# A change to a kernel

A Trainium2 kernel in raw Bass. Each change is traced through the code before it is run; then its result is given, and at the end why.

## The inputs

From the reference program:

~~~python
D_MODEL = 1024
BATCH = 1
SEQ = 512
DEPTH = 2
GRID_W = 64
CTX_LEN = 256
EPS = 1e-6
F32 = jnp.float32
A_HEADS = 4
A_HEAD_DIM = 64
A_WIDTH = A_HEADS * A_HEAD_DIM
A_CHUNK = 128
B_HEADS = 8
B_NOPE = 64
B_ROPE = 32
B_QK = B_NOPE + B_ROPE
B_V = 64
B_WIDTH = B_HEADS * B_V
B_Q_RANK = 256
B_KV_RANK = 128
B_QBLOCK = 128
ROPE_THETA = 10000.0
C_HEADS = 4
C_DK = 64
C_DV = 64
C_KWIDTH = C_HEADS * C_DK
C_WIDTH = C_HEADS * C_DV
C_CHUNK = 64
D_MIX = A_WIDTH + B_WIDTH + C_WIDTH
IN_SPLITS = (A_WIDTH, A_WIDTH, B_Q_RANK, B_KV_RANK, B_ROPE, C_KWIDTH, C_KWIDTH, C_KWIDTH, C_WIDTH, C_WIDTH)
D_IN = sum(IN_SPLITS)
SPLIT_IDX = tuple(sum(IN_SPLITS[:i + 1]) for i in range(len(IN_SPLITS) - 1))
P_HEADS = 8
P_KEY_DIM = 256
P_N_KEYS = 128
P_N_EXPERTS = P_N_KEYS * P_N_KEYS
P_TOPK = 16
P_TOKEN_BLOCK = 128
kernel_name = 'hybrid_dit_gmlp_mla_hgrn2_peer'
_drawn_inputs = setup_inputs
def setup_inputs(seed: int = 0) -> dict:
    key = jax.random.key(seed)
    ks = jax.random.split(key, 26)
    def nrm(k, shape, scale=1.0):
        return jax.random.normal(k, shape, dtype=F32) * scale
    def gain(k, shape):
        return 1.0 + 0.02 * jax.random.normal(k, shape, dtype=F32)
    return {
        'x': nrm(ks[0], (BATCH, SEQ, D_MODEL)),
        'c': nrm(ks[1], (BATCH, D_MODEL)),
        'ctx': nrm(ks[2], (BATCH, CTX_LEN, D_MODEL)),
        'c_ctx': nrm(ks[3], (D_MODEL,)),
        'ln1_w': gain(ks[4], (DEPTH, D_MODEL)),
        'ln2_w': gain(ks[5], (DEPTH, D_MODEL)),
        'w_mod': nrm(ks[6], (DEPTH, D_MODEL, 6 * D_MODEL), 0.5 * D_MODEL ** -0.5),
        'b_mod': nrm(ks[7], (DEPTH, 6 * D_MODEL), 0.02),
        'w_in': nrm(ks[8], (DEPTH, D_MODEL, D_IN), D_MODEL ** -0.5),
        'w_out': nrm(ks[9], (DEPTH, D_MIX, D_MODEL), D_MIX ** -0.5),
        'a_norm_w': gain(ks[10], (DEPTH, A_WIDTH)),
        'a_w_s': nrm(ks[11], (DEPTH, A_HEADS, A_CHUNK, A_CHUNK), A_CHUNK ** -0.5),
        'a_b_s': gain(ks[12], (DEPTH, A_HEADS, A_CHUNK)),
        'b_q_norm_w': gain(ks[13], (DEPTH, B_Q_RANK)),
        'b_w_uq': nrm(ks[14], (DEPTH, B_Q_RANK, B_HEADS * B_QK), B_Q_RANK ** -0.5),
        'b_kv_norm_w': gain(ks[15], (DEPTH, B_KV_RANK)),
        'b_w_ukv': nrm(ks[16], (DEPTH, B_KV_RANK, B_HEADS * (B_NOPE + B_V)), B_KV_RANK ** -0.5),
        'b_q_head_norm_w': gain(ks[17], (DEPTH, B_QK)),
        'b_k_head_norm_w': gain(ks[18], (DEPTH, B_QK)),
        'c_lb_logits': nrm(ks[19], (DEPTH, 2, C_KWIDTH)),
        'c_out_norm_w': gain(ks[20], (DEPTH, C_DV)),
        'p_w_q': nrm(ks[21], (DEPTH, D_MODEL, P_HEADS * P_KEY_DIM), D_MODEL ** -0.5),
        'p_sub_keys': nrm(ks[22], (DEPTH, P_HEADS, 2, P_N_KEYS, P_KEY_DIM // 2), (P_KEY_DIM // 2) ** -0.5),
        'p_u': nrm(ks[23], (DEPTH, P_N_EXPERTS, D_MODEL), D_MODEL ** -0.5),
        'p_v': nrm(ks[24], (DEPTH, P_N_EXPERTS, D_MODEL), 1.0),
    }
def setup_inputs(seed=0):
    import zlib
    import numpy as np
    out = dict(_drawn_inputs(seed))
    spreads = {}
    factors = {'a_norm_w': 2.968,
     'a_b_s': 3.076,
     'b_q_norm_w': 7.634,
     'b_kv_norm_w': 4.848,
     'b_q_head_norm_w': 7.867,
     'b_k_head_norm_w': 6.51,
     'c_out_norm_w': 3.658}
    for name, (base, spread) in spreads.items():
        noise = np.random.default_rng([zlib.crc32(name.encode()), seed]).standard_normal(out[name].shape)
        drawn = base * np.exp(spread * noise) if base else spread * noise
        out[name] = __import__('jax').numpy.asarray(drawn.astype(out[name].dtype))
    for name, factor in factors.items():
        out[name] = (out[name] * factor).astype(out[name].dtype)
    return out
~~~

## The kernel

This version passes the check below. Parts that the changes do not touch are left out, as marked.

~~~python
from collections import defaultdict
from contextlib import ExitStack
import numpy as np
import concourse.bass as bass
from concourse import mybir
P = 128
DEPTH = 2
D = 1024
KD = D // P
NCTX, NLAT = 256, 512
T = NCTX + NLAT
NTT = T // P
# ... lines 13 to 21 left out
BH, BN, BR, BV = 8, 64, 32, 64
# ... lines 23 to 31 left out
MOD_OWN, MOD_NEXT = (32, 16), (24, 8)
# ... lines 33 to 35 left out
MOD_CALLS = ((0, 1, 2, 3), (0, 2))
MOD_AFTER = ((9, 5, 5, 5), (4, 2, 2))
HELD_AT = 14
IN_TILES, OUT_TILES, WQ_TILES, EXPERT_TILES = 18, 8, 16, 256
# ... lines 40 to 46 left out
RAW, SPLIT = 4, 4
# ... lines 48 to 50 left out
MIX_ORDER = (0, 1, 6, 7, 2, 3, 4, 5)
MIX_AT = {BH - 2: (0, 4), BH - 1: (4, 7)}
# ... lines 53 to 76 left out
class Counts:
# ... lines 78 to 80 left out
    def at(self, sem, count):
        return count if self.i is None else self.i * self.rate[sem] + count
    def upto(self, sem, k=1):
        self.n[sem] += k
        return self.at(sem, self.n[sem])
    def bank(self, sem):
        return self.n[sem] % 4
    def enter(self, i, rate):
        self.i, self.rate, self.entry = i, rate, dict(self.n)
    def leave(self, count):
        for sem in list(self.n):
            gained = self.n[sem] - self.entry.get(sem, 0)
            assert not gained or gained == self.rate.get(sem), (sem, gained, self.rate.get(sem))
            self.n[sem] = self.entry.get(sem, 0) + count * gained
        self.i = None
def build_program(nc, mod_pairs, mod_tiles, tiles, x_in, consts, params, bmod, cond, cond_rows, arow, aws, bw, keys, lblog, rope, expert_pairs, rows0, rows1, gates, out):
# ... lines 97 to 119 left out
    hi_done = semaphore("hi_done")
    lo_done = semaphore("lo_done")
    tile_passed = semaphore("tile_passed")
    psum_V_full = semaphore("psum_V_full")
    psum_V_free = semaphore("psum_V_free")
    psum_A_full = semaphore("psum_A_full")
    psum_A_free = semaphore("psum_A_free")
# ... lines 127 to 181 left out
    pt_ready = semaphore("pt_ready")
    pt_used = semaphore("pt_used")
    acc_free = semaphore("acc_free")
# ... lines 185 to 189 left out
    x_ready = semaphore("x_ready")
# ... lines 191 to 216 left out
    split_hi = place("split_hi", [P, SPLIT, KD, P], F32R)
    split_lo = place("split_lo", [P, SPLIT, KD, P], F32R)
    HB = at[0]
    h_hi = place("h_hi", [P, KD, T], F32R)
    h_lo = place("h_lo", [P, KD, T], F32R)
# ... lines 222 to 229 left out
    small = place("small", [P, 160])
# ... lines 231 to 336 left out
    for l in range(DEPTH):
        n, at_r = DENSE[l][1], 0
        for bufs, name, shape, dt in ((W_hi, "W_hi", [P, 2, n], F32R), (W_lo, "W_lo", [P, 2, n], F32R),
                                      (gel, "gel", [P, 2, n], F32), (g_in, "g_in", [P, 2, n // TB, 4 * TB], F32),
                                      (rows, "rows", [P, RINGS[l], 2 * D], F32)):
            bufs.append(in_r("%s%d" % (name, l), at_r, shape, dt))
            at_r += int(np.prod(shape[1:])) * 4
        assert at_r <= 67328
    psV = nc.alloc_psum_tensor("psV", [P, 4, 512], F32)
    psA = nc.alloc_psum_tensor("psA", [P, 4, 512], F32)
    def resident(q):
        return psV[:, q] if q < 4 else psA[:, q - 3]
    def y_bank(j, c):
        return psV[:, 0] if j == 2 else psA[:, 2 * j + c]
    IN0 = [l * LAYER_TILES for l in range(DEPTH)]
    OUT0 = [n + IN_TILES for n in IN0]
    WQ0 = [n + OUT_TILES for n in OUT0]
    EX0 = [n + WQ_TILES for n in WQ0]
# ... lines 355 to 364 left out
    def tile_row(n):
        l, t = divmod(n, LAYER_TILES)
        assert t < PLAIN_TILES
# ... lines 368 to 373 left out
    def _(pe):
        seen = Counts()
        tile_n = [0]
        passed = [0]
        fresh = [None]
        def mm(out_, lhsT, rhs, start, stop, last=False):
            ins = nc.tensor.matmul(out_, lhsT, rhs, start=start, stop=stop)
            if passed[0] and not last:
                ins.then_inc(tile_passed, passed[0])
                passed[0] = 0
            return ins
        def next_tile():
            n = tile_n[0]
            tile_n[0] += 1
            pe.wait_ge(hi_done, seen.upto(hi_done))
            pe.wait_ge(lo_done, seen.upto(lo_done))
            return n % SPLIT
        def three(out_, a_hi, a_lo, b_hi, b_lo, start, stop):
            mm(out_, a_hi, b_hi, start, False)
            mm(out_, a_hi, b_lo, False, False)
            return mm(out_, a_lo, b_hi, False, stop, last=stop)
        def feature_tile(ring, segs, banks=2):
            w = next_tile()
            ps, full, free = (psA, psum_A_full, psum_A_free) if ring == "A" else (psV, psum_V_full, psum_V_free)
            f = seen.bank(free)
            pe.wait_ge(free, seen.upto(free, banks))
            order, ready = fresh[0] or (range(KD), None)
            fresh[0] = None
            for b, (s, n, _) in enumerate(segs):
                for i, c in enumerate(order):
                    if b == 0 and ready is not None:
                        pe.wait_ge(ready, seen.upto(ready))
                    ins = three(ps[:, f + b, 0:n], split_hi[:, w, c], split_lo[:, w, c],
# ... lines 407 to 412 stand in the diff
            for s, n, _ in segs:
                f = seen.bank(psum_A_free)
                pe.wait_ge(psum_A_free, seen.upto(psum_A_free, 2))
                for t in range(n // P):
                    tok = slice(s + t * P, s + (t + 1) * P)
                    for c in range(KD):
                        ins = three(psA[:, f + t // 2, t % 2 * 2 * P:(t % 2 + 1) * 2 * P], h_hi[:, c, tok], h_lo[:, c, tok],
                                    split_hi[:, w:w + 2, c], split_lo[:, w:w + 2, c], c == 0, c == KD - 1)
                ins.then_inc(psum_A_full, 2)
            passed[0] += 2
        def sum_rows(segs, matrix, src, steps=1, rows=P):
            f = seen.bank(psum_A_free)
            pe.wait_ge(psum_A_free, seen.upto(psum_A_free, 2))
            for b, (s, n, _) in enumerate(segs):
# ... lines 427 to 430 left out
        def modulation():
            f = seen.bank(psum_V_free)
            pe.wait_ge(psum_V_free, seen.upto(psum_V_free, 4))
            for m in range(PE_SLOTS):
                pe.wait_ge(mod_landed[m], seen.upto(mod_landed[m], 16))
                for j in range(2):
                    for c in range(KD):
                        ins = nc.tensor.matmul(psV[:, f, 4 * m + 2 * j:4 * m + 2 * j + 2], mod_w[m][:, j, c], c_raw[:, c],
                                               start=c == 0, stop=c == KD - 1)
            ins.then_inc(psum_V_full, 4)
        def sum_squares(f, k, segs):
            pe.wait_ge(sq_ready, seen.upto(sq_ready))
            for b, (s, n, _) in enumerate(segs):
                ins = mm(psA[:, f + b, 0:n], ones, sq[:, k % 2, s:s + n], k == 0, k == KD - 1, last=b == len(segs) - 1)
            if k < KD - 2:
                ins.then_inc(sq_used, 1)
            if k == KD - 1:
                ins.then_inc(psum_A_full, 2)
        def norm(l):
            f = seen.bank(psum_A_free)
            pe.wait_ge(psum_A_free, seen.upto(psum_A_free, 2))
            for k in range(KD):
                sum_squares(f, k, segs_of(l, True))
            fresh[0] = (range(KD), h_ready)
# ... lines 455 to 459 left out
        def in_projection(l):
            own, both = segs_of(l, False), segs_of(l, True)
            for p in range(IN_TILES):
                if p in (4, 8):
                    token_pair(own if p == 4 else both)
                    if p == 8:
                        pe.wait_ge(bsq_ready, seen.upto(bsq_ready))
                        sum_rows(own, ones, lambda k: krx[:, k], 2)
                elif HELD_AT <= p < HELD_AT + 2:
# ... lines 469 to 475 stand in the diff
                        sum_rows(both, ones, lambda k: krx[:, 1])
        def gated_mlp(l):
            segs = segs_of(l, False)
            pe.wait_ge(vn_ready, seen.upto(vn_ready))
            pe.wait_ge(aw_landed, seen.upto(aw_landed, 48))
            for hp in range(2):
                f = seen.bank(psum_V_free)
                pe.wait_ge(psum_V_free, seen.upto(psum_V_free, 2))
                for b, (s, n, _) in enumerate(segs):
                    for t in range(n // P):
                        tt = s // P + t
                        for hd in range(2):
                            h = 2 * hp + hd
                            ins = mm(psV[64 * hd:64 * hd + 64, f + b, t * P:(t + 1) * P], av[:, tt, 64 * h:64 * h + 64],
                                     a_wsT[:, h], True, True, last=hd == 1)
                ins.then_inc(psum_V_full, 2)
        def hgrn(l):
            own = segs_of(l, False)
            for n in range(IN0[l], OUT0[l]):
# ... lines 495 to 504 left out
            for i in range(NTT - 1):
                f = seen.bank(psum_V_free)
                pe.wait_ge(psum_V_free, seen.upto(psum_V_free, 2))
                for d in range(2):
                    c = (chunk_f, chunk_b)[d][i]
                    for t in range(2):
                        dt = 2 * d + t
                        ins = mm(psV[:, f, dt * P:(dt + 1) * P], khT[:, c, dt], ci[:, c, t * P:(t + 1) * P],
                                 True, True, last=dt == 3)
                ins.then_inc(psum_V_full, 2)
            pe.wait_ge(qexp_ready, seen.upto(qexp_ready))
            pe.wait_ge(state_ready, seen.upto(state_ready))
            def scores(u):
# ... lines 518 to 520 left out
                f = seen.bank(psum_V_free)
                pe.wait_ge(psum_V_free, seen.upto(psum_V_free, 2))
                for hd in range(2):
                    r = slice(64 * hd, 64 * hd + 64)
                    for half in range(2):
# ... lines 526 to 528 left out
                        for li in range(1, NLB):
                            mm(psV[hs, f + hd, (li - 1) * 64:li * 64], lvl[r, 0, li, hs], lvl[r, 1, li, hs], True, True)
                        mm(psV[hs, f + hd, 384:448], kk_sum[r, hp, cs], cq[r, hp, cs], True, True)
                        ins = mm(psV[hs, f + hd, 448:512], lvl[r, 0, 0, hs], lvl[r, 1, 0, other], True, True,
                                 last=hd == 1 and half == 1)
                ins.then_inc(psum_V_full, 2)
            def output(u, fo):
# ... lines 536 to 552 left out
                if end:
                    ins.then_inc(psum_A_full, 2)
                    pe.wait_ge(psum_A_full, seen.n[psum_A_free])
                    out_full[l].append(seen.n[psum_A_free])
# ... lines 557 to 561 left out
            pe.wait_ge(psum_V_full, seen.n[psum_V_free])
# ... lines 563 to 571 left out
        def attention(l):
            own, both = segs_of(l, False), segs_of(l, True)
# ... lines 574 to 604 left out
            def max_rows(h):
# ... lines 606 to 608 left out
                for b, (s, n, _) in enumerate(own):
                    for q in range(n // P):
                        c = NEGMAX + 4 * b + q
                        ins = mm(psA[BQK:BQK + 1, f + b, q * P:(q + 1) * P], small[:, c:c + 1], ident, True, True, last=True)
# ... lines 613 to 621 left out
            def values(h, s, n, j, halves_):
                slot, pairs = seen.n[pt_used] % PT_SLOTS, (NTT if s else NCTX // P) // 2
                for b in halves_:
                    if b == 0:
                        pe.wait_ge(pt_ready, seen.upto(pt_ready))
                    ins = mm(psV[:, 0 if s else 1, 0:n], vt[:, 2 * j + b, h // 2, h % 2 * BV:h % 2 * BV + 2 * BV], pt[:, slot, b, 0:n],
# ... lines 628 to 631 left out
            for b in range(RAW):
                seen.n[raw_landed[b]] += 16 * MOD_OWN[l] // RAW
            pe.wait_ge(psum_V_free, seen.n[psum_V_free] + 4)
# ... lines 635 to 644 left out
            for h in range(-1, BH):
                now, after, later = h >= 0, h + 1 < BH, h + 2 < BH
# ... lines 647 to 652 left out
                if now:
                    if h == 0:
                        pe.wait_ge(v_ready, seen.upto(v_ready))
                    pe.wait_ge(acc_free, seen.upto(acc_free))
# ... lines 657 to 682 left out
                elif context:
# ... lines 684 to 689 left out
                if now:
                    values(h, *last, (1,))
        def out_projection(l):
            segs = segs_of(l, False)
# ... lines 694 to 703 stand in the diff
            segs = segs_of(l, False)
            pe.wait_ge(keys_landed, seen.upto(keys_landed, 16))
            def score(t):
                pe.wait_ge(q_ready, seen.upto(q_ready))
                f = seen.bank(psum_V_free)
                pe.wait_ge(psum_V_free, seen.upto(psum_V_free, 2))
                for b, (s, n, _) in enumerate(segs):
                    for j in range(n // P):
# ... lines 712 to 721 stand in the diff
                pe.wait_ge(psum_A_free, seen.upto(psum_A_free, 2))
                for p0 in range(0, P, count):
                    for k in range(KD):
                        o_ = psA[p0:p0 + count, f + k // 4, (k % 4) * P:(k % 4 + 1) * P]
                        mm(o_, h_hi[:, k, t0:t0 + count].bitcast(F32), ident, True, False)
                        ins = mm(o_, h_lo[:, k, t0:t0 + count].bitcast(F32), ident, False, True, last=True)
                ins.then_inc(psum_A_full, 2)
            f = seen.bank(psum_V_free)
            pe.wait_ge(psum_V_free, seen.upto(psum_V_free, 2))
            for n in range(OUT0[l], EX0[l]):
                seen.n[raw_landed[n % RAW]] += 16
            mod_bank, mod_done = f, [0]
            def modulate(count):
                for i in range(mod_done[0], mod_done[0] + count):
                    mod_tile(psV[:, mod_bank, 2 * i:2 * i + 2], (EX0[l] + i) % RAW)
                mod_done[0] += count
            s0, n0 = DENSE[l]
            for i, tt in enumerate(range(s0 // P, (s0 + n0) // P)):
# ... lines 740 to 748 left out
            pe.sem_inc(psum_V_full, 2)
            for n in range(EX0[l], EX0[l] + EXPERT_TILES, 2):
                seen.n[raw_landed[n % RAW]] += 16
        def build_gates(l):
            tb0, tb1 = gate_blocks(l)
            assert not passed[0]
            with pe.Fori(0, (tb1 - tb0) // 2) as i:
                seen.enter(i, {oh_ready: 2 * GROUPS, oh_first: 2 * GROUPS, oh_last: GROUPS, psum_A_free: 2 * GROUPS})
# ... lines 757 to 770 left out
        def experts(l):
            s0, n = DENSE[l]
            tok = slice(s0, s0 + n)
            def apply_u(w):
                pe.wait_ge(gelu_ready, seen.at(gelu_ready, seen.n[gelu_ready] + 2))
                seen.n[gelu_ready] += 1
                for k in range(KD):
                    ins = three(psA[:, 0, 0:n], split_hi[:, w, k], split_lo[:, w, k],
                                h_hi[:, k, tok], h_lo[:, k, tok], k == 0, k == KD - 1)
                ins.then_inc(u_full, 1)
                passed[0] += 1
            pieces = RESIDENT[l]
            def apply_v(w, c, part, first=False, end=False):
                for i in part:
                    k, a, b, q, c0 = pieces[i]
                    closing = all(p[3] != q for p in pieces[i + 1:])
                    ins = three(resident(q)[:, c0:c0 + b - a], split_hi[:, w, k], split_lo[:, w, k], W_hi[l][:, c, a:b],
# ... lines 788 to 790 left out
            def cycled(w0, w1):
                k = CYCLED[l]
                pe.wait_ge(gelu_ready, seen.at(gelu_ready, seen.n[gelu_ready] + 2))
                for c, w in enumerate((w0, w1)):
                    ins = three(psA[:, 0, 0:n], split_hi[:, w, k], split_lo[:, w, k], W_hi[l][:, c], W_lo[l][:, c],
                                c == 0, c == 1)
                ins.then_inc(cycled_full, 1)
            def superblock(first=False, end=False):
                if not end:
                    u0 = next_tile()
                    if not first and CYCLED[l] is not None:
# ... lines 802 to 823 left out
            pe.wait_ge(psum_V_free, seen.n[psum_V_free] + 4)
# ... lines 825 to 851 left out
        pe.sem_inc(acc_free, 1)
        pe.sem_inc(psum_V_free, 4)
# ... lines 854 to 865 left out
        pe.wait_ge(psum_V_full, seen.n[psum_V_free])
    @block.sync
    def _(sp):
        seen = Counts()
# ... lines 870 to 939 left out
    def _(pool):
        seen = Counts()
# ... lines 942 to 953 left out
        for l in range(DEPTH):
# ... lines 955 to 968 left out
            def first_one_hots(i, last):
                for g in range(2 * GROUPS):
# ... lines 971 to 975 left out
                    elif g < 2 * GROUPS - 1:
# ... lines 977 to 982 left out
            with pool.Fori(0, steps) as i:
                seen.enter(i, {oh_passed: 2 * GROUPS, pool_chain: 2 * GROUPS})
# ... lines 985 to 1014 left out
            pool.wait_ge(x_ready, 3 + 2 * l)
# ... lines 1016 to 1020 left out
    def _(act):
        seen = Counts()
        seen.n[psum_A_free] = 4
        A = nc.scalar.activation
        splits = [0]
        def split_to(end):
            while splits[0] < end:
                n = splits[0]
                splits[0] += 1
                if n % LAYER_TILES < PLAIN_TILES or n % 2 == 0:
                    act.wait_ge(raw_landed[n % RAW], seen.upto(raw_landed[n % RAW], 16))
                if n >= SPLIT:
                    act.wait_ge(tile_passed, seen.at(tile_passed, n - SPLIT + 1))
                A(split_hi[:, n % SPLIT].rearrange("p k n -> p (k n)"), raw[:, n % RAW, :], ACT.Copy).then_inc(hi_done, 1)
                act.wait_ge(hi_done, seen.upto(hi_done))
# ... lines 1036 to 1041 left out
            act.wait_ge(sq_ready, seen.upto(sq_ready))
        def norm(l, which):
            segs = segs_of(l, which == 0)
            t0 = segs[-1][0]
# ... lines 1046 to 1051 stand in the diff
                ins = A(root[:, s:s + n], psA[:, f + b, 0:n], ACT.Ln, bias=EPS_COL, scale=1.0 / D)
            ins.then_inc(psum_A_free, 2)
            act.wait_ge(psum_A_free, seen.upto(psum_A_free, 2))
            A(root[:, t0:T], root[:, t0:T], ACT.Exp, scale=-0.5).then_inc(root_ready, 1)
            act.wait_ge(root_ready, seen.upto(root_ready))
            for k in range(KD):
                act.wait_ge(tmp_ready, seen.upto(tmp_ready))
                for s, n, j in segs:
                    shift = mod[:, l * 48 + which * 24 + k, j:j + 1]
# ... lines 1061 to 1068 stand in the diff
                ins = A(dst[rows, s:s + n], psA[src_rows, f + b, 0:n], fn, **kw)
            return ins
        def token_values(dst, segs):
            for s, n, _ in segs:
# ... lines 1073 to 1076 left out
        def in_projection(l):
            own = segs_of(l, False)
            both = segs_of(l, True)
            for p in range(IN_TILES):
                split_to(min(IN0[l] + p + 4, OUT0[l]))
                if p in (4, 8):
                    token_values(av if p == 4 else ci, own if p == 4 else both)
# ... lines 1084 to 1097 left out
                if p < 4:
                    copy_pair(f, both, ACT.Sigmoid, lf[:, p])
                    ins = copy_pair(f, both, ACT.Sigmoid, kk[:, p], scale=-1.0)
                elif p < 8:
                    ins = copy_pair(f, own, ACT.Copy, bq[:, p - 6])
                elif p == 13:
                    act.wait_ge(bn_ready, seen.upto(bn_ready))
                    copy_pair(f, both, ACT.Copy, krx[:, 0], slice(64, 96))
                    ins = copy_pair(f, both, ACT.Copy, krx[:, 1], slice(64, 96), slice(96, 128))
                elif p == 10:
                    ins = copy_pair(f, both, ACT.Copy, bkv[:])
# ... lines 1109 to 1116 left out
                elif p == 10:
                    A(krx[:, 1], bkv[:], ACT.Square).then_inc(bsq_ready, 1)
                    act.wait_ge(bsq_ready, seen.upto(bsq_ready))
                elif p == 11:
                    latent_root(1, both, 128)
                if p == 3:
                    act.sem_inc(gate_raw, 1)
                    act.wait_ge(f_ready, seen.upto(f_ready))
                    A(lf[:], lf[:], ACT.Ln).then_inc(logf_ready, 1)
                    act.wait_ge(logf_ready, seen.upto(logf_ready))
            banks = []
            for t in range(2):
                banks.append(seen.bank(psum_A_full))
# ... lines 1130 to 1133 left out
            for t in range(2):
                f, full = held[l][2 * t:2 * t + 2]
                act.wait_ge(psum_V_full, full)
                for b, (s, n, _) in enumerate(own):
                    ins = A(cg[:, t, s:s + n], psV[:, f + b, 0:n], ACT.Silu)
                ins.then_inc(psum_V_free, 2)
                act.wait_ge(psum_V_free, full + 4)
            act.sem_inc(proj_ready, 1)
        def latent_root(j, segs, width):
# ... lines 1143 to 1145 left out
            for b, (s, n, _) in enumerate(segs):
                ins = A(krx[:, j, s:s + n], psA[:, f + b, 0:n], ACT.Ln, bias=EPS_COL, scale=1.0 / width)
# ... lines 1148 to 1151 left out
        def value_root():
            act.wait_ge(a_sums, seen.upto(a_sums))
            A(small[:, 24:48], small[:, 0:24], ACT.Ln, bias=EPS_COL, scale=1.0 / 64).then_inc(act_chain, 1)
            act.wait_ge(act_chain, seen.upto(act_chain))
            A(small[:, 24:48], small[:, 24:48], ACT.Exp, scale=-0.5).then_inc(a_root, 1)
# ... lines 1157 to 1186 left out
        def attention(l):
            own, both = segs_of(l, False), segs_of(l, True)
# ... lines 1189 to 1212 left out
            def roots(hp=None):
# ... lines 1214 to 1225 left out
                if hp is not None:
# ... lines 1227 to 1230 left out
                    for b, (s, n, _) in enumerate(own):
                        ins = A(o_rt[:, s:s + n], psA[:, f + b, 0:n], ACT.Ln, bias=EPS_COL, scale=1.0 / 64)
# ... lines 1233 to 1237 left out
                if hp is not None:
# ... lines 1239 to 1252 left out
            def max_row(h):
                f = seen.bank(psum_A_full)
                act.wait_ge(psum_A_full, seen.upto(psum_A_full, 2))
                for b, (s, n, _) in enumerate(own):
# ... lines 1257 to 1260 left out
            def take_out(h):
                r = slice(64 * (h % 2), 64 * (h % 2) + 64)
                others = slice(64 - 64 * (h % 2), 128 - 64 * (h % 2))
                if h % 2 == 0 and h >= 4:
                    act.wait_ge(pair_divided, l * BH // 2 + h // 2 - 1)
                act.wait_ge(pt_used, pairs_before + (h + 1) * PT_PAIRS[l] // BH)
                for b, (s, n, _) in enumerate(own):
                    A(sums[r, h // 2 % 2, s:s + n], psV[others, b, 0:n], ACT.Copy)
                    ins = A(mixF[r, 2 + h // 2, s:s + n], psV[r, b, 0:n], ACT.Copy)
                ins.then_inc(acc_free, 1)
                act.wait_ge(acc_free, 2 + l * BH + h)
# ... lines 1272 to 1286 left out
            for h in range(-1, BH):
                now, after, later = h >= 0, h + 1 < BH, h + 2 < BH
# ... lines 1289 to 1300 left out
                if h in (0, 1):
                    A(o_sq[:, t0:T], mixF[:, 6 + h, t0:T], ACT.Square).then_inc(osq_ready, 1)
                    act.wait_ge(osq_ready, seen.upto(osq_ready))
                if later:
# ... lines 1305 to 1320 stand in the diff
                A(h_hi[:, k, T0[0]:T], mixF[:, k, T0[0]:T], ACT.Copy).then_inc(mix_ready, 1)
                act.wait_ge(mix_ready, seen.upto(mix_ready))
        def route(l):
            segs = segs_of(l, False)
            for t in range(WQ_TILES):
                split_to(min(WQ0[l] + t + 3, EX0[l]))
# ... lines 1327 to 1351 left out
            split_to(EX0[l] + 2)
        def build_gates(l):
# ... lines 1354 to 1383 left out
            with act.Fori(0, rounds - 1) as i:
                seen.enter(i, {psum_A_full: 2 * GROUPS, psum_A_free: 2 * GROUPS, oh_distance: GROUPS, oh_last: GROUPS,
# ... lines 1386 to 1389 left out
        def experts(l):
# ... lines 1391 to 1417 left out
            split_to(EX0[l] + 4)
            for c in range(2):
                gelu(c, 0)
                split_to(EX0[l] + 5 + c)
                high(c, 0)
            spread = ((1, 1, 1, 1, 1), (0, 1, 1, 0, 1))[l]
            for s in range(NSUPER):
                base = EX0[l] + 4 * s + 6
                for c in range(2):
# ... lines 1427 to 1429 left out
                    split_to(min(base + c + 1, end))
                    weigh(spread[1] if c == 0 else 0)
                for c in range(2):
                    split_to(min(base + c + 3, end))
# ... lines 1434 to 1436 left out
            assert unit[0] == UNITS[l]
            split_to(min(EX0[l] + EXPERT_TILES + 2, N_TILES))
# ... lines 1439 to 1441 left out
        EPS_COL, EPS96_COL = small[:, 150:151], small[:, 151:152]
# ... lines 1443 to 1452 left out
        for l in range(DEPTH):
            T0[0] = segs_of(l, False)[-1][0]
            act.wait_ge(x_ready, seen.upto(x_ready))
            act.wait_ge(x_landed, 16 * KD)
            norm(l, 0)
            in_projection(l)
            hgrn(l)
            attention(l)
            for t in range(OUT_TILES):
# ... lines 1462 to 1468 stand in the diff
            experts(l)
    @block.vector
    def _(dve):
        seen = Counts()
        seen.n[psum_V_free] = 4
        V = nc.vector
        splits = [0]
        def split_one():
# ... lines 1477 to 1483 left out
            V.tensor_tensor(split_lo[:, n % SPLIT].rearrange("p k n -> p (k n)"), raw[:, n % RAW, :],
                            split_hi[:, n % SPLIT].rearrange("p k n -> p (k n)").bitcast(F32), ALU.subtract).then_inc(lo_done, 1)
            dve.wait_ge(lo_done, seen.upto(lo_done))
        def split_to(end):
            while splits[0] < end:
                split_one()
        def norm(l, which):
            segs = segs_of(l, which == 0)
            t0 = segs[-1][0]
            dve.wait_ge(root_ready, seen.upto(root_ready))
            def lo(k):
                dve.wait_ge(hhi_ready, seen.upto(hhi_ready))
                for s, n, j in segs:
                    shift = mod[:, l * 48 + which * 24 + k, j:j + 1]
                    ins = V.scalar_tensor_tensor(h_lo[:, k, s:s + n], tmp[:, k % 2, s:s + n], shift,
                                                 h_hi[:, k, s:s + n].bitcast(F32), ALU.add, ALU.subtract)
# ... lines 1500 to 1507 stand in the diff
                ins.then_inc(tmp_ready, 1)
                dve.wait_ge(tmp_ready, seen.upto(tmp_ready))
                if k:
# ... lines 1511 to 1539 left out
        def value_squares(l):
            t0 = segs_of(l, False)[-1][0] // P
            dve.wait_ge(av_squared, seen.upto(av_squared))
            V.tensor_reduce(small[:, 4 * t0:24], av_sq[:, t0:].rearrange("p t (h c) -> p (t h) c", c=64), AX.X, ALU.add).then_inc(a_sums, 1)
            dve.wait_ge(a_sums, seen.upto(a_sums))
        def value_norm(l):
# ... lines 1546 to 1548 left out
            V.tensor_tensor(v4, v4, small[:, 24 + 4 * t0:48].unsqueeze(2).broadcast_to([P, 24 - 4 * t0, 64]), ALU.mult).then_inc(dve_chain, 1)
# ... lines 1550 to 1568 left out
        def in_projection(l):
            for p in range(IN_TILES):
                split_to(min(IN0[l] + p + 4, OUT0[l]))
                if p == 3:
                    log_forget(l)
                elif p == 4:
                    decay_sums()
                elif p == 5:
                    value_squares(l)
                elif p == 6:
                    value_norm(l)
                elif p == 7:
                    decayed_keys()
                elif p in (9, 12):
                    latent_norm(l, p == 12)
            for sem in (psum_V_full, psum_V_free):
                seen.n[sem] += 4
        def gated_mlp(l):
            segs = segs_of(l, False)
            for hp in range(2):
                f = seen.bank(psum_V_full)
                dve.wait_ge(psum_V_full, seen.upto(psum_V_full, 2))
# ... lines 1591 to 1594 left out
                ins.then_inc(psum_V_free, 2)
                dve.wait_ge(psum_V_free, seen.upto(psum_V_free, 2))
            t0 = segs[-1][0]
            V.tensor_tensor(mixF[:, 0:2, t0:T], mixF[:, 0:2, t0:T], au[:, :, t0:T], ALU.mult)
        def hgrn(l):
# ... lines 1600 to 1637 left out
            for i in range(NTT - 1):
                f = seen.bank(psum_V_full)
                dve.wait_ge(psum_V_full, seen.upto(psum_V_full, 2))
                for d in range(2):
                    order = chunk_f if d == 0 else chunk_b
# ... lines 1643 to 1649 left out
                ins.then_inc(psum_V_free, 2)
                dve.wait_ge(psum_V_free, seen.upto(psum_V_free, 2))
# ... lines 1652 to 1663 left out
            def scores(u):
                f = seen.bank(psum_V_full)
                dve.wait_ge(psum_V_full, seen.upto(psum_V_full, 2))
# ... lines 1667 to 1671 left out
                V.tensor_copy(att[:, u % 2, 1], psV[:, f:f + 2, 448:512]).then_inc(psum_V_free, 2)
                V.tensor_reduce(att[:, u % 2, 0], attm[:].rearrange("p h l t -> p h t l"), AX.X, ALU.add).then_inc(att_ready, 1)
                dve.wait_ge(psum_V_free, seen.upto(psum_V_free, 2))
# ... lines 1675 to 1703 left out
        def attention(l):
            own, both = segs_of(l, False), segs_of(l, True)
# ... lines 1706 to 1713 left out
            for j, w in enumerate(("qhw", "qrw", "khw", "krw")):
# ... lines 1715 to 1741 left out
            def row_max(b, q):
                c = NEGMAX + 4 * b + q
                dve.wait_ge(scores_ready, seen.upto(scores_ready))
                if b == 0:
                    src, dst = psV[:, 2:4, :].rearrange("p b n -> p (b n)")[:, 0:T], small[:, c:c + 1]
                else:
                    src, dst = psV[:, 2:4, 0:NCTX], small[:, c:c + 2]
                V.tensor_reduce(dst, src, AX.X, ALU.max, negate=True).then_inc(negmax_ready, 1)
                dve.wait_ge(negmax_ready, seen.upto(negmax_ready))
            def divide(hp):
                dve.wait_ge(acc_free, 1 + l * BH + 2 * hp + 2)
                total = sums[:, hp % 2, t0:T]
                V.reciprocal(total, total).then_inc(dve_chain, 1)
                dve.wait_ge(dve_chain, seen.upto(dve_chain))
                o_ = mixF[:, 2 + hp, t0:T]
                V.tensor_tensor(o_, o_, total, ALU.mult).then_inc(pair_divided, 1)
# ... lines 1758 to 1764 stand in the diff
                slot = (OUT0[l] + i) % RAW
                w = raw[:, slot, :]
                if i == 0:
# ... lines 1768 to 1774 left out
            for h in range(-1, BH):
                if h + 1 < BH:
# ... lines 1777 to 1788 left out
                if h + 2 < BH:
# ... lines 1790 to 1794 left out
                                           ALU.mult, ALU.mult).then_inc(o_normed, 1)
                    dve.wait_ge(o_normed, seen.upto(o_normed))
                    V.tensor_tensor(mixF[:, 6 + h, t0:T], mixF[:, 6 + h, t0:T], cg[:, h, t0:T], ALU.mult).then_inc(dve_chain, 1)
                    dve.wait_ge(dve_chain, seen.upto(dve_chain))
# ... lines 1799 to 1813 stand in the diff
            for k in chunks:
                i = mixed[0] % 2
                mixed[0] += 1
                V.tensor_copy(mix_r[:, i, t0:T], mixF[:, k, t0:T]).then_inc(dve_chain, 1)
                dve.wait_ge(dve_chain, seen.upto(dve_chain))
                V.tensor_tensor(h_lo[:, k, t0:T], mixF[:, k, t0:T], mix_r[:, i, t0:T].bitcast(F32), ALU.subtract).then_inc(mix_lo, 1)
                dve.wait_ge(mix_lo, seen.upto(mix_lo))
        def add_gated(l, part, k, f, segs, banks=2):
            for b, (s, n, j) in enumerate(segs):
                ins = V.scalar_tensor_tensor(xT[:, k, s:s + n], psV[:, f + b, 0:n], mod[:, l * 48 + part * 8 + k, j:j + 1],
                                             xT[:, k, s:s + n], ALU.mult, ALU.add)
            ins.then_inc(psum_V_free, banks)
            dve.wait_ge(psum_V_free, seen.upto(psum_V_free, banks))
        def x_signal():
            dve.sem_inc(x_ready, 1)
        def route(l):
            segs = segs_of(l, False)
            tts = [(b, tt, tt - s // P) for b, (s, n, _) in enumerate(segs) for tt in range(s // P, (s + n) // P)]
            for t in range(WQ_TILES):
                split_to(min(WQ0[l] + t + 3, EX0[l]))
                f = seen.bank(psum_V_full)
                dve.wait_ge(psum_V_full, seen.upto(psum_V_full, 2))
                def s_of(b, j):
                    return psV[:, f + b, j * P:(j + 1) * P]
# ... lines 1838 to 1844 left out
                ins.then_inc(psum_V_free, 2)
                dve.wait_ge(psum_V_free, seen.upto(psum_V_free, 2))
# ... lines 1847 to 1857 left out
            for tt in route_order(l):
# ... lines 1859 to 1900 left out
                V.tensor_copy(small[:, 128:136], best[:, :, 0]).then_inc(dve_chain, 1)
                dve.wait_ge(dve_chain, seen.upto(dve_chain))
                V.tensor_tensor(best[:], best[:], small[:, 128:136].unsqueeze(2).broadcast_to([P, PH, TOPK]), ALU.subtract).then_inc(cand_raw, 1)
# ... lines 1904 to 1920 left out
                V.tensor_reduce(small[:, 136:144], best[:], AX.X, ALU.add).then_inc(dve_chain, 1)
                dve.wait_ge(dve_chain, seen.upto(dve_chain))
                V.reciprocal(small[:, 136:144], small[:, 136:144]).then_inc(dve_chain, 1)
# ... lines 1924 to 1941 left out
                V.tensor_tensor(sel[:, 2].rearrange("p (h k) -> p h k", h=PH), best[:],
                                small[:, 136:144].unsqueeze(2).broadcast_to([P, PH, TOPK]), ALU.mult).then_inc(sel_ready, 1)
                dve.wait_ge(sel_ready, seen.upto(sel_ready))
            f = seen.bank(psum_V_full)
            dve.wait_ge(psum_V_full, seen.upto(psum_V_full, 2))
            n = slice(NEXT0[l], NEXT0[l] + MOD_NEXT[l])
            V.tensor_tensor(mod[:, n, :], psV[:, f, 0:2 * MOD_NEXT[l]].rearrange("p (n j) -> p n j", j=2),
                            bm[:, n].unsqueeze(2).broadcast_to([P, MOD_NEXT[l], 2]), ALU.add).then_inc(psum_V_free, 2)
            dve.wait_ge(psum_V_free, seen.upto(psum_V_free, 2))
# ... lines 1951 to 1970 left out
        def experts(l):
# ... lines 1972 to 2051 left out
            for j, (t0, count) in enumerate(GATHERED[l]):
                dve.wait_ge(y_full, seen.upto(y_full))
                which = 0 if t0 >= NCTX else 1
# ... lines 2055 to 2061 left out
        dve.sem_inc(x_ready, 1)
# ... lines 2063 to 2065 left out
        V.memset(small[:, 151:152], BQK * EPS).then_inc(dve_chain, 1)
# ... lines 2067 to 2088 left out
        dve.wait_ge(psum_V_full, seen.upto(psum_V_full, 4))
        V.tensor_tensor(mod[:, 0:n, :], psV[:, f, 0:2 * n].rearrange("p (n j) -> p n j", j=2),
                        bm[:, 0:n].unsqueeze(2).broadcast_to([P, n, 2]), ALU.add).then_inc(psum_V_free, 4)
        dve.wait_ge(psum_V_free, seen.upto(psum_V_free, 4))
# ... lines 2093 to 2108 left out
        for l in range(DEPTH):
# ... lines 2110 to 2115 left out
            for t in range(OUT_TILES):
                split_to(OUT0[l] + t + 3)
                f = seen.bank(psum_V_full)
                dve.wait_ge(psum_V_full, seen.upto(psum_V_full, 2))
# ... lines 2120 to 2160 left out
def kernel(x, c, ctx, c_ctx, ln1_w, ln2_w, w_mod, b_mod, w_in, w_out, a_norm_w, a_w_s, a_b_s,
# ... lines 2162 to 2165 left out
    A = np.asarray
# ... lines 2167 to 2197 left out
    mods = np.concatenate([tiles_of(w_mod[l]) for l in range(DEPTH)])
# ... lines 2199 to 2242 left out
~~~

## The check

Each version is built for the chip and then run in the instruction-level simulator with its race detector on. The run must end, and the outputs must be finite and agree with the reference within bounds. A version can fail by a data race, a semaphore race, a deadlock, NaN or inf, wrong values, a read of memory that it has not written, or a refusal by the build. The simulator fills memory that was never written with NaN and refuses most reads of bytes that still belong to an earlier tile.

## Change 1, to the kernel above

~~~diff
--- before.py
+++ after.py
@@ -407,6 +407,35 @@
                                 h_hi[:, c, s:s + n], h_lo[:, c, s:s + n], i == 0, i == KD - 1)
             ins.then_inc(full, banks)
             passed[0] += 1
+        def feature_pair(ring, segs, join=0, before_join=None):
+            ps, full, free = (psA, psum_A_full, psum_A_free) if ring == "A" else (psV, psum_V_full, psum_V_free)
+            order, ready = fresh[0]
+            fresh[0] = None
+            w, f = [], []
+            def enter():
+                w.append(next_tile())
+                f.append(seen.bank(free))
+                pe.wait_ge(free, seen.upto(free, 2))
+            def chunk(j, i):
+                c = order[i]
+                for b, (s, n, _) in enumerate(segs):
+                    ins = three(ps[:, f[j] + b, 0:n], split_hi[:, w[j], c], split_lo[:, w[j], c],
+                                h_hi[:, c, s:s + n], h_lo[:, c, s:s + n], i == 0, i == KD - 1)
+                if i == KD - 1:
+                    ins.then_inc(full, 2)
+            enter()
+            for i in range(KD):
+                if i == join:
+                    if before_join is not None:
+                        pe.wait_ge(*before_join)
+                    enter()
+                    for j in range(join):
+                        chunk(1, j)
+                pe.wait_ge(ready, seen.upto(ready))
+                chunk(0, i)
+                if i >= join:
+                    chunk(1, i)
+            passed[0] += 2
         def token_pair(segs):
             w = next_tile()
             next_tile()
@@ -469,7 +498,9 @@
                     held[l].append(seen.bank(psum_V_free))
                     feature_tile("V", own)
                     held[l].append(seen.n[psum_V_free])
-                elif p not in (5, 9):
+                elif p == 0:
+                    feature_pair("A", both, 0 if l else 4)
+                elif p not in (1, 5, 9):
                     feature_tile("A", both if p < 4 or p in (10, 13) else own)
                     if p == 11:
                         pe.wait_ge(bsq_ready, seen.upto(bsq_ready))
@@ -694,10 +725,12 @@
             f = seen.bank(psum_A_free)
             pe.wait_ge(psum_A_free, seen.upto(psum_A_free, 2))
             fresh[0] = (MIX_ORDER, mix_ready)
-            for t in range(OUT_TILES):
+            assert seen.bank(psum_V_free) == 2
+            feature_pair("V", segs, KD - 1, (acc_free, 1 + (l + 1) * BH))
+            for t in range(2, OUT_TILES):
                 feature_tile("V", segs)
-                if t:
-                    sum_squares(f, t - 1, segs)
+                for k in range(0 if t == 2 else t - 1, t):
+                    sum_squares(f, k, segs)
             sum_squares(f, KD - 1, segs)
             fresh[0] = (range(KD), h_ready)
         def route(l):
@@ -712,10 +745,11 @@
                         ins = mm(psV[:, f + b, j * P:(j + 1) * P], q_hp[:, t % 2, s + j * P:s + (j + 1) * P],
                                  keysT[:, t], True, True, last=(j + 1) * P == n)
                 ins.then_inc(psum_V_full, 2)
-            for t in range(WQ_TILES):
+            feature_pair("A", segs)
+            score(0)
+            for t in range(2, WQ_TILES):
                 feature_tile("A", segs)
-                if t:
-                    score(t - 1)
+                score(t - 1)
             score(WQ_TILES - 1)
             for t0, count in GATHERED[l]:
                 f = seen.bank(psum_A_free)
@@ -1046,6 +1080,9 @@
             if which == 0:
                 for k in range(KD):
                     square(k, t0)
+            A(small[:, 152:153], EPS_COL, ACT.Ln)
+            if which:
+                act.wait_ge(x_ready, seen.upto(x_ready))
             f = seen.bank(psum_A_full)
             act.wait_ge(psum_A_full, seen.upto(psum_A_full, 2))
             for b, (s, n, _) in enumerate(segs):
@@ -1061,8 +1098,8 @@
                     ins = A(h_hi[:, k, s:s + n], tmp[:, k % 2, s:s + n], ACT.Identity, bias=shift)
                 ins.then_inc(hhi_ready, 1)
                 act.wait_ge(hhi_ready, seen.upto(hhi_ready))
-                if l == 0 and which == 0 and k == 3:
-                    split_to(1)
+                if l == 0 and which == 0 and k in (1, 2):
+                    split_to(k)
         def copy_pair(f, segs, fn, dst, rows=slice(0, P), src_rows=None, **kw):
             src_rows = src_rows or rows
             for b, (s, n, _) in enumerate(segs):
@@ -1305,16 +1342,16 @@
                     roots(h if h in (0, 1) else None)
                 if after:
                     max_row(h + 1)
-                if h in MIX_AT:
-                    mix_high(MIX_ORDER[MIX_AT[h][0]:MIX_AT[h][1]])
             act.wait_ge(head_ready, seen.upto(head_ready))
             for b in range(RAW):
                 seen.n[raw_landed[b]] += 16 * MOD_OWN[l] // RAW
+            split_to(OUT0[l] + 1)
+            mix_high(MIX_ORDER[0:4])
             act.wait_ge(pt_used, pairs_before + PT_PAIRS[l])
-            split_to(OUT0[l] + 1)
             take_out(BH - 1)
+            mix_high(MIX_ORDER[4:6])
             split_to(OUT0[l] + 2)
-            mix_high(MIX_ORDER[KD - 1:])
+            mix_high(MIX_ORDER[6:])
         def mix_high(chunks):
             for k in chunks:
                 act.wait_ge(mix_lo, seen.upto(mix_lo))
@@ -1462,7 +1499,6 @@
                 split_to(OUT0[l] + t + 3)
                 act.wait_ge(x_added, seen.upto(x_added))
                 square(t, T0[0])
-            act.wait_ge(x_ready, seen.upto(x_ready))
             norm(l, 1)
             route(l)
             build_gates(l)
@@ -1500,8 +1536,8 @@
                 ins.then_inc(h_ready, 1)
                 dve.wait_ge(h_ready, seen.upto(h_ready))
             for k in range(KD):
-                if l == 0 and which == 0 and k == 5:
-                    split_to(1)
+                if l == 0 and which == 0 and k in (3, 5):
+                    split_to(k // 2)
                 for s, n, j in segs:
                     ins = V.scalar_tensor_tensor(tmp[:, k % 2, s:s + n], xT[:, k, s:s + n],
                                                  modA[:, l, which, k, j:j + 1], root[:, s:s + n], ALU.mult, ALU.mult)
@@ -1758,7 +1794,7 @@
                 dve.wait_ge(pair_divided, seen.upto(pair_divided))
             mods = [0]
             def modulate(h, call):
-                if h < 0 or call not in MOD_CALLS[l]:
+                if h == BH - 1 or call not in MOD_CALLS[l]:
                     return
                 i = mods[0]
                 mods[0] += 1
@@ -1799,15 +1835,17 @@
                 modulate(h, 3)
                 if h > 0 and h % 2 == 0:
                     divide(h // 2 - 1)
-                if h in MIX_AT:
-                    mix_split(l, MIX_ORDER[MIX_AT[h][0]:MIX_AT[h][1]])
+            assert mods[0] == MOD_OWN[l]
+            mix_split(l, MIX_ORDER[0:4])
+            split_to(OUT0[l] + 1)
+            mix_split(l, MIX_ORDER[4:KD - 1])
+            split_to(OUT0[l] + 2)
+            divide(BH // 2 - 1)
+            mix_split(l, MIX_ORDER[KD - 1:])
             n = slice(OWN0[l], OWN0[l] + MOD_OWN[l])
             V.tensor_tensor(mod[:, n, :], mod_sum[:, 0:MOD_OWN[l]], bm[:, n].unsqueeze(2).broadcast_to([P, MOD_OWN[l], 2]),
                             ALU.add).then_inc(dve_chain, 1)
             dve.wait_ge(dve_chain, seen.upto(dve_chain))
-            split_to(OUT0[l] + 1)
-            divide(BH // 2 - 1)
-            mix_split(l, MIX_ORDER[KD - 1:])
         mixed = [0]
         def mix_split(l, chunks):
             t0 = segs_of(l, False)[-1][0]
~~~

### Trace

1. Hunks in order.
   - PE gains `feature_pair`: two tiles, two bank pairs, one `fresh` order.
   - The in-projection uses it for p 0 and 1 (join 4 for l=0, 0 for l=1).
   - The out-projection uses it on V (join 7, wait on `acc_free`). `sum_squares` 0 and 1 follow tile 2.
   - Route uses it on A.
   - ACT norm adds `A(small[:, 152:153], EPS_COL, ACT.Ln)` and takes over the `x_ready` wait. First-layer splits move to k=1,2.
   - The ACT attention tail is reordered. DVE norm splits at k=3,5. `modulate` runs at h=-1..6. The DVE tail is reordered.

2. `feature_pair` banks, in-projection.
   - Norm holds two A banks, the first `enter()` takes the other two, and the second takes norm's pair.
   - Can the second `enter()` hang? It needs ACT's `ins.then_inc(psum_A_free, 2)`, issued right after Ln and before any `h_hi`. ACT needs no later PE work for it.
   - The two accumulations sit in different banks, so one start flag clears none of the other's bits. Matmuls complete in program order, as the Trainium skill's TensorE page says, so `full` rises by 2 for tile 0 and then 2 for tile 1.

3. Join 4, l=0.
   - PE first needs lo_done 1. DVE gives it at k=3 (`split_to(3 // 2)`), which needs hi_done 1, given by ACT after hhi(1). ACT has tmp(1) by then.
   - At i=4 PE needs lo_done 2. DVE's k=5 gives it, with hi_done 2 coming after ACT's k=2.
   - DVE waits on no matmul here. `chunk(1, 0..3)` reads h chunks already waited for, and i=7 uses `h_ready` 8. Eight waits in all.

4. Join 0, l=1.
   - Both tiles are needed before `h_ready`. ACT's experts end with `split_to(EX0+258)`, and DVE reaches them at the latest in `split_to(IN0 + p + 4)` after its norm, which needs nothing further from PE.
   - Slot reuse for IN0+1 needs tile_passed IN0-2. The norm's two-segment `sum_squares` has a non-last matmul that flushes what is pending. No cycle.

5. `passed[0] += 2` comes only after the pair. Does a split starve?
   - ACT at p=0 splits through IN0+3, whose slot needs tile_passed IN0; that is flushed.
   - It then frees tile 0's banks. At p=1 it needs tile_passed IN0+1.
   - PE's tile p=2 needs tile IN0+2 (already split) and the banks ACT freed at p=0. Its first matmul adds 2, and ACT proceeds.

6. Out-projection banks. `assert seen.bank(psum_V_free) == 2`:
   - Printed V claims in l=0 are modulation 4, held tiles 4, MLP 4 and state updates 5*2=10, then 2 per score unit. An even number of units gives 22+4m, so 2 mod 4.
   - Afterwards come 16 (out), 32 (scores) and 2 (modulate), reaching 0; layer 1 adds 4+4+10 and again gives 2. The score unit count and some expert lines are left out.
   - Banks 2,3 held attention scores. The final `values` waits `pt_ready`, after ACT's exponentials, and row_max precedes those through negmax.

7. Accumulator banks 0,1 at join 7.
   - `take_out(7)` raises `acc_free` to 2+8l+7 = 9+8l. The wait is 1+(l+1)*8 = 9+8l: equal.
   - The increment rides on ACT's last read of psV, so tile 1 cannot overwrite a bank being read.

8. Tail order, ACT against DVE.
   - DVE does mix_lo 1-4, then split OUT0 (ACT has it first), mix_lo 5-7, then split OUT0+1.
   - ACT does split OUT0, mix_high 4, pt_used, take_out(7), mix_high needing mix_lo 6 (available), split OUT0+1, then the last two.
   - DVE's divide(3) needs acc_free 9+8l (given by take_out), then mix_lo 8. ACT's seventh needs 7 and its eighth needs 8. PE's chunks 0-6 consume mix_ready as it comes; its tile 1 waits for acc_free, then lo_done of OUT0+1. All close.
   - Contents: chunks 2,3,4 were divided at h=2,4,6. Chunk 5 is split only after divide(3). Writes into h come no earlier than before, so any overlay there gains no hazard.

9. Square schedule.
   - ACT squares 0 and 1 use the two slots without `sq_used`. For t=2 it splits OUT0+4, needing tile_passed OUT0+1.
   - PE's tile 2 needs OUT0+2 (split at t=0) and banks 2,3 (DVE t=0), and its first matmul flushes 2. Then k=0,1 are summed, releasing slots.
   - With one segment in layer 1 `sum_squares` flushes nothing, yet ACT's t=3 split needs OUT0+2 passed, and tile 3's first matmul supplies it before its own sum. The last trip sums 6, then 7: each k once.

10. Route. The order was tile 0, tile 1, score 0, tile 2; it remains so. Tiles WQ0 and WQ0+1 are split by t=7 (`OUT0+10`). ACT's t=1 needs tile_passed WQ0, flushed at the latest by the pair's first matmul. The pair's own two are flushed by score(0)'s non-last matmuls.

11. The dummy Ln reads EPS_COL before the psum_A_full wait. Could the vector memset be unordered in layer 0?
    - Squares 2..7 recycle `sq` through `sq_used`, raised by PE matmuls. PE between those and the old `psum_A_full` waits only on `sq_ready`, ACT's own, so any ordering the old wait carried arrives already. The wait inside `square` is left out, but two slots force it.
    - Column 152 lies inside `small[P,160]`, and no printed line reads it. Ln(1e-6) is finite. `x_ready` still precedes the root and shift reads for which=1.

12. `modulate` at h=-1.
    - Eight values of h remain: 32 and 16 tiles, as MOD_OWN. Before, h=7 had to reach every call; the `h < 0` guard suggests they also ran at -1.
    - The tiles are done by h=6, so raw slots free for OUT0 before ACT's earlier split. The product scratch and the i == 0 lines are left out. The final `mod` add still precedes DVE's out-projection use.

13. Weighing. No printed line yields a fault. The riskiest new access is tile 1's write into psV banks 0,1, closed by `pe.wait_ge(*before_join)` at 9+8l. The residue is the hidden scratch of the h=-1 modulation and the bank assertion. The forecast is a pass.

Verdict before the run: it passes the check (chance of passing: 80 in 100).

### Result

The version failed with a data race.

~~~text
RaceCondition: Single-core race (core 0)
WRITE(split_hi_51) without proper synchronization with prior op READ(vt_106) which is PE instruction #1959, but this WRITE is only synchronized with PE instructions through #1958.
Prior Instruction I-2474 :  PE Matmult wait:S[pt_ready]>=30 out=[dt.float32@psV_set:[[2048, 128], [1, 512]]] in=[dt.float32@pt_105_set+2048:[[3072, 128], [1, 512]], dt.float32@vt_106_set+2176:[[4608, 128], [1, 128]]] start_tensor_calc=False stop_tensor_calc=False tile_size=(128, 128) tile_position=(0, 0) 
Current Instruction I-12289 : ACT Activation wait:S[tile_passed]>=15 out=[dt.float32r@split_hi_51_set+2048:[[4096, 128], [1, 1024]]] in=[dt.float32@raw_50_set+2048:[[4096, 128], [1, 1024]], 0, 1, 0] func=ActivationFunctionType.Copy  update:S[hi_done]++1
~~~

## Trying a fix

The write is ACT's split: `tile_passed>=15` means n - SPLIT + 1 = 15, so n = 18 = OUT0[0], slot 2. The read is PE's value matmul behind `pt_ready>=30`; vt offset 2176 decodes as token tile 2, head 7 (likely strides 768 and 192). The race shows that vt and `split_hi` share bytes. The change put ACT's `split_to(OUT0[l] + 1)` before `act.wait_ge(pt_used, pairs_before + PT_PAIRS[l])`. Its `tile_passed` wait concerns only an in-projection tile, so head 7's values may still be running. Step 8 checked for cycles, not this overlay. The split must follow the full `pt_used` count; `mix_high(MIX_ORDER[0:4])` can stay ahead of it. DVE's `split_lo` follows `hi_done`, so the same move orders it. ACT's second split already follows.

~~~diff
--- before.py
+++ after.py
@@ -1346,7 +1346,7 @@
             for b in range(RAW):
                 seen.n[raw_landed[b]] += 16 * MOD_OWN[l] // RAW
-            split_to(OUT0[l] + 1)
             mix_high(MIX_ORDER[0:4])
             act.wait_ge(pt_used, pairs_before + PT_PAIRS[l])
+            split_to(OUT0[l] + 1)
             take_out(BH - 1)
             mix_high(MIX_ORDER[4:6])
~~~

The split now follows every counted value matmul, as before the change, in both layers. No cycle appears: DVE gives `mix_lo` 1 to 4 before it waits for this split, and head 7's values need only exponentials and `take_out(6)`, both earlier. No count changes. Faults later in the run may have been hidden: the out-projection pair, route, and layer 1 with its h=-1 modulation scratch. A pass is likelier than not. Chance of passing: 77 in 100.

The patched version read memory that it had not written, or went out of bounds.

~~~text
RuntimeError: Attempt to read data for sbuf tensor mod_sum_120 (id: 77) accessed memory that's potentially conflicting with
  - split_lo_52 (line 213, 
~~~

### A second try, on top of the first

The vt race is gone; the first patch was right, and a second fault now shows. The message, cut after `split_lo_52 (line 213,`, names a read of mod_sum on bytes that now belong to `split_lo`. DVE's `mod` add is the printed read of `mod_sum`. Before the change it preceded `split_to(OUT0[l] + 1)`; the change put it behind that split and `split_to(OUT0[l] + 2)`, so a split claims its bytes first. Step 12 asked only whether the add precedes its use. The add must return ahead of both splits; after `mix_split(l, MIX_ORDER[0:4])` it has all sums by the `mods[0]` assertion. The late reads of `sums` and `mix_r` precede the add on DVE and were not refused, so `divide` and `mix_split` stay put.

~~~diff
--- before.py
+++ after.py
@@ -1838,4 +1838,8 @@
             assert mods[0] == MOD_OWN[l]
             mix_split(l, MIX_ORDER[0:4])
+            n = slice(OWN0[l], OWN0[l] + MOD_OWN[l])
+            V.tensor_tensor(mod[:, n, :], mod_sum[:, 0:MOD_OWN[l]], bm[:, n].unsqueeze(2).broadcast_to([P, MOD_OWN[l], 2]),
+                            ALU.add).then_inc(dve_chain, 1)
+            dve.wait_ge(dve_chain, seen.upto(dve_chain))
             split_to(OUT0[l] + 1)
             mix_split(l, MIX_ORDER[4:KD - 1])
@@ -1843,8 +1847,4 @@
             divide(BH // 2 - 1)
             mix_split(l, MIX_ORDER[KD - 1:])
-            n = slice(OWN0[l], OWN0[l] + MOD_OWN[l])
-            V.tensor_tensor(mod[:, n, :], mod_sum[:, 0:MOD_OWN[l]], bm[:, n].unsqueeze(2).broadcast_to([P, MOD_OWN[l], 2]),
-                            ALU.add).then_inc(dve_chain, 1)
-            dve.wait_ge(dve_chain, seen.upto(dve_chain))
         mixed = [0]
         def mix_split(l, chunks):
~~~

The add reads `mod_sum` before DVE writes any out-projection tile into `split_lo`, as it did before the change. It keeps its own `dve_chain` wait, waits for no other engine and changes no total, so no cycle can form. The modulations end at h=6, so the sums are complete. Still untried are the out-projection pair, route and layer 1, where another hidden overlay may wait; a pass remains likelier. Chance of passing: 80 in 100.

The patched version passed the check.

The run confirms both moves together, but not each remaining hunk alone; it was not run on a chip. The patch cures both faults: the split again follows `pt_used`, and the add again precedes the splits. It gives up ACT's early `split_to(OUT0[l] + 1)` beside head 7 and the add's later place at the end of DVE's tail; the rest of the change stays. That `split_lo` follows `hi_done`, and that `take_out(6)` comes earlier, were guesses at left-out lines.

## Why change 1 failed

The first rule is that a write into shared bytes waits until their last reader is done. Before the change `act.wait_ge(pt_used, pairs_before + PT_PAIRS[l])` supplied that, since the full count comes only after the last pair's use. The rule comes from the code and the message. A chip would be exposed too: the Trainium skill's overview says that engines run in parallel and that unsynchronised access to the same memory is a real hazard.

The second rule is that the last read of a buffer's contents comes before the next write of whatever reuses its bytes, on one engine as well. There the order on DVE protected `mod_sum`: the add, with its `dve_chain` wait, stood ahead of DVE's first out-projection split.

The trace in hindsight. Step 8 listed "ACT does split OUT0, mix_high 4, pt_used, take_out(7)" and tested the order for deadlock and for `h` contents. It never asked what the wait had protected when it stood before the split. Step 12 cleared the `raw` slots, the source of the earlier split, and left the destination `split_hi` unasked. It also checked the `mod` add only against its later use, not against the splits that now came before it. Step 9 named the wrong matmul, though nothing turned on it: the count `OUT0+2` that ACT's t=3 split needs is reached at tile 2's first matmul, which flushes the pair's two, and not at tile 3's.

The printed code gave a clue to the first fault. `take_out` has its own wait, `pairs_before + (h + 1) * PT_PAIRS[l] // BH`, and for h = 7 this equals `pairs_before + PT_PAIRS[l]`. The separate wait was redundant for `take_out(BH - 1)`, and the one other call between them in the passing kernel was `split_to(OUT0[l] + 1)`. For the second, the printed order was the clue: the add stood before that split on DVE. The placement of `vt` and `mod_sum` is not printed, so both moves called for a question about shared bytes.

Step 13's "No printed line yields a fault" was false. Its residue named the scratch of the h=-1 modulation, but neither the moved `split_hi` write nor the moved add.

To carry over. When a buffer write is moved ahead of a semaphore wait, find what that wait covered; if the next call repeats the same wait with the same value, that is a sign that the wait was there for the moved write. When a read is moved behind a write, even on one engine, ask whether the two buffers share bytes.
